# A change to a kernel

A Trainium2 kernel in Tile for eight cores. Each change is traced through the code before it is run; then its result is given, and at the end why.

## The inputs

From the reference program:

~~~python
D_MODEL = 1024
BATCH = 1
SEQ = 1024
DEPTH = 2
CTX_LEN = 256
GRID_W = 64
N_MIXERS = 2
EPS = 1e-6
FN_EXPAND = 2
FN_WIDTH = FN_EXPAND * D_MODEL
FN_GROUPS = 8
FN_GROUP_DIM = FN_WIDTH // FN_GROUPS
DN_HEADS = 8
DN_DK = 128
DN_DV = 256
DN_QK_WIDTH = DN_HEADS * DN_DK
DN_V_WIDTH = DN_HEADS * DN_DV
DN_QKV_WIDTH = 2 * DN_QK_WIDTH + DN_V_WIDTH
DN_PROJ_WIDTH = DN_QKV_WIDTH + DN_V_WIDTH + 4 * DN_HEADS
DN_CONV = 3
DN_CHUNK = 64
N_FOURIER_LAYERS = (DEPTH + 1) // 2
N_DELTA_LAYERS = DEPTH // 2
kernel_name = "hybrid_fourier_gdn_prefix_backbone"
_drawn_inputs = setup_float32
def setup_float32(seed: int = 0) -> dict:
    key = jax.random.key(0)
    ks = jax.random.split(key, 20)
    f32 = jnp.float32
    D = D_MODEL
    nrm = lambda k, shape, s: jax.random.normal(k, shape, f32) * s
    log_dt = jax.random.uniform(ks[15], (N_DELTA_LAYERS, 2, DN_HEADS), f32,
                                math.log(1e-3), math.log(1e-1))
    dt = jnp.exp(log_dt)
    return {
        "x": nrm(ks[0], (BATCH, SEQ, D), 1.0),
        "c": nrm(ks[1], (BATCH, D), 1.0),
        "ctx": nrm(ks[2], (BATCH, CTX_LEN, D), 1.0),
        "c_ctx": nrm(ks[3], (D,), 1.0),
        "mod_w": nrm(ks[4], (DEPTH, D, 3 * D), 0.5 * D ** -0.5),
        "mod_b": nrm(ks[5], (DEPTH, 3 * D), 0.01),
        "norm_g": 1.0 + nrm(ks[6], (DEPTH, D), 0.01),
        "final_g": 1.0 + nrm(ks[7], (D,), 0.01),
        "fn_w_in": nrm(ks[8], (N_FOURIER_LAYERS, D, 2 * FN_WIDTH), D ** -0.5),
        "fn_w_grp": nrm(ks[9], (N_FOURIER_LAYERS, FN_GROUPS, FN_GROUP_DIM, FN_GROUP_DIM), FN_GROUP_DIM ** -0.5),
        "fn_w_out": nrm(ks[10], (N_FOURIER_LAYERS, FN_WIDTH, D), FN_WIDTH ** -0.5),
        "dn_w_in": nrm(ks[11], (N_DELTA_LAYERS, D, DN_PROJ_WIDTH), D ** -0.5),
        "dn_conv": nrm(ks[12], (N_DELTA_LAYERS, DN_CONV, DN_CONV, DN_QKV_WIDTH), 1.0 / DN_CONV),
        "dn_a_log": jnp.log(jax.random.uniform(ks[13], (N_DELTA_LAYERS, 2, DN_HEADS), f32, 1.0, 16.0)),
        "dn_dt_bias": dt + jnp.log(-jnp.expm1(-dt)),
        "dn_norm_g": 1.0 + nrm(ks[14], (N_DELTA_LAYERS, DN_DV), 0.01),
        "dn_w_out": nrm(ks[16], (N_DELTA_LAYERS, DN_V_WIDTH, D), DN_V_WIDTH ** -0.5),
    }
def setup_float32(seed=0):
    import zlib
    import numpy as np
    out = dict(_drawn_inputs(seed))
    spreads = {}
    factors = {'ctx': 29.168,
     'c_ctx': 29.956,
     'mod_b': 5.865,
     'norm_g': 8.0,
     'final_g': 34.193,
     'dn_norm_g': 59.831}
    for name, (base, spread) in spreads.items():
        noise = np.random.default_rng([zlib.crc32(name.encode()), seed]).standard_normal(out[name].shape)
        drawn = base * np.exp(spread * noise) if base else spread * noise
        out[name] = __import__('jax').numpy.asarray(drawn.astype(out[name].dtype))
    for name, factor in factors.items():
        out[name] = (out[name] * factor).astype(out[name].dtype)
    return out
def setup_inputs():
    return {k: jnp.asarray(v).astype(jnp.bfloat16) for k, v in setup_float32(0).items()}
~~~

## The kernel

This version passes the check below. Parts that the changes do not touch are left out, as marked.

~~~python
import itertools
from contextlib import ExitStack
import ml_dtypes
import numpy as np
import concourse.bass as bass
from concourse.replica_groups import PhysicalAddress, get_dma_mask_from_physical, logical_to_physical_core_id
from concourse import mybir
from concourse.kernels.custom_comms.mesh import (
    tile_mesh_allgather_device as allgather,
    tile_mesh_alltoall_device as alltoall,
)
F32 = mybir.dt.float32
BF = mybir.dt.bfloat16
# ... lines 14 to 18 left out
EPS = 1e-6
# ... lines 20 to 28 left out
def constants():
# ... lines 30 to 37 left out
    cb = np.concatenate(
# ... lines 39 to 48 left out
    ev = 2 * np.pi * ((l * 2 * a) % 1024) / 1024
# ... lines 50 to 57 left out
class Evac:
    def __init__(self, scalar, vector):
        self.scalar, self.vector, self.a, self.d = scalar, vector, 0.0, 0.0
    def pick(self, n, eng):
        ca, cd = 190 + n / 1.2, 150 + n / 0.96
        if eng is None:
            eng = "a" if self.a + ca <= self.d + cd else "d"
# ... lines 65 to 69 left out
    def copy(self, out, in_, n, scale=None, eng=None):
        if self.pick(n, eng) == "a":
            if scale is None:
                self.scalar.copy(out, in_)
            else:
                self.scalar.activation(out, in_, AF.Copy, scale=scale)
        elif scale is None:
            self.vector.tensor_copy(out, in_)
        else:
            self.vector.tensor_scalar(out, in_, scale, None, op0=ALU.mult)
    def shift(self, out, in_, bias, n, eng=None):
        if self.pick(n, eng) == "a":
            self.scalar.activation(out, in_, AF.Identity, bias=bias)
        else:
            self.vector.tensor_scalar(out, in_, bias, None, op0=ALU.add)
class Tables:
# ... lines 86 to 90 left out
    def load(self, name):
        p = self.scalar.preload_act_table_set(name)
        for u in self.users:
            self.after(p.ins, u)
        self.cur, self.users = p.ins.name, []
    def act(self, *args, **kw):
        i = self.scalar.activation(*args, **kw)
        self.after(i.ins, self.cur)
        self.users.append(i.ins.name)
        return i
# ... lines 101 to 111 left out
def kernel(tc, ins, outs):
    nc = tc.nc
    pid = nc.sync.partition_id()
    P, T, V, S = nc.gpsimd, InOrder(tc, nc.tensor), InOrder(tc, nc.vector), InOrder(tc, nc.scalar)
    ev = Evac(S, V)
    tb = Tables(tc, S)
    load = nc.sync.dma_start
# ... lines 119 to 123 left out
    with ExitStack() as stack:
        cst = stack.enter_context(tc.sbuf_pool(name="cst", bufs=1))
        ps = stack.enter_context(tc.psum_pool(name="ps", bufs=8))
        def bank(dt=F32, tag="b"):
            return ps.tile([128, 512 if dt == F32 else 1024], dt, name=tag, tag=tag, bufs=4)
        cb = cst.tile([128, cb_np.shape[1]], BF, name="cb")
# ... lines 130 to 132 left out
        ident, ones = cb[:, 0:128], cb[:, 128:256]
# ... lines 134 to 136 left out
        eye32 = cb[:, 1026:1058]
# ... lines 138 to 153 left out
        p0 = l0.__enter__()
# ... lines 155 to 158 left out
        lnb = p0.tile([128, 160], F32, name="lnb")
        sq = p0.tile([128, 8, 160], BF, name="sq")
        xT = p0.tile([128, 8, 160], F32, name="xT")
        hT = p0.tile([128, 8, 160], F32, name="hT")
        vrow = p0.tile([128, 128], BF, name="vrow")
        xs = p0.tile([128, 2, 1024], BF, name="xs")
        load(out=cb[:, 0:128], in_=cb_d[:, 0:128])
        load(out=xs[:, 0, :], in_=ins["x"][0, bass.ds(pid * 128, 128), :])
        load(out=xs[0:32, 1, :], in_=ins["ctx"][0, bass.ds(pid * 32, 32), :])
        S.dma_start(out=vrow[0:8, :], in_=ins["c"][0].rearrange("(r p) -> r p", p=128))
        S.dma_start(out=vrow[8:16, :], in_=ins["c_ctx"][:].rearrange("(r p) -> r p", p=128))
        S.dma_start(out=vrow[16:32, :], in_=ins["norm_g"][:, :].rearrange("l (r p) -> (l r) p", p=128))
        S.dma_start(out=vrow[32:38, :], in_=ins["mod_b"][:, :].rearrange("l (r p) -> (l r) p", p=128))
        mw = [p0.tile([128, 8, 384], BF, name="mw")] * 2
        load(out=mw[0][:], in_=ins["mod_w"][0].rearrange("(k p) n -> p k n", p=128))
        w0 = p0.tile([128, 8, 2, 256], BF, name="w0")
        wi = ins["fn_w_in"][0].rearrange("(k p) n -> p k n", p=128)
        load(out=w0[:, :, 0, :], in_=wi[:, :, bass.ds(pid * 256, 256)])
        load(out=w0[:, :, 1, :], in_=wi[:, :, bass.ds(pid * 256 + 2048, 256)])
        dfc = p0.tile([128, 2, 2, 256], BF, name="dfc")
        wg = p0.tile([128, 2, 256], BF, name="wg")
        dft = p0.tile([128, 4, 2, 2, 256], BF, name="dft")
        def behind(d, first, why):
            for x in d:
                tc.add_manual_dep(x.ins, first.name, mybir.DependencyInfo(
                    mybir.DependencyClass.Sync, mybir.DependencyReason.DATA), reason=why)
        def more_loads(first):
            d = []
            d.append(load(out=dfc[:], in_=dfc_d[:, :, :, :]))
            d.append(load(out=wg[:], in_=ins["fn_w_grp"][0, 0].rearrange("(k p) n -> p k n", p=128)))
            d.append(load(out=cb[:, 128:], in_=cb_d[:, 128:]))
            d.append(load(out=dft[:].rearrange("p l a b c -> p l (a b c)"), in_=dft_d[:, :, :]))
            d.append(load(out=mw[1][:], in_=ins["mod_w"][1].rearrange("(k p) n -> p k n", p=128)))
            wo = ins["fn_w_out"][0].rearrange("(r m p) n -> p r m n", p=128, m=2)
            for mt in range(2):
                for q in range(2):
                    d.append(load(out=wo0[:, 4 * q:4 * q + 4, mt, :], in_=wo[:, 4 * q:4 * q + 4, mt, :]))
            d += [
                load(out=wab[:], in_=wd[:, :, 6144:6176]),
# ... lines 198 to 211 stand in the diff
            P.memset(wb[:], 0.0)
            P.tensor_copy(wb[:, 128:160], ident[0:32, 0:32])
            P.tensor_copy(wabf[:], wab[:])
# ... lines 215 to 221 stand in the diff
        wd = ins["dn_w_in"][0].rearrange("(k p) n -> p k n", p=128)
        cw = ins["dn_conv"][0].rearrange("a b n -> (a b) n")
        def late_loads(first):
            d = [
                load(out=mk[:], in_=mk_d[:, :, :, :]),
                load(out=ng[:], in_=ins["dn_norm_g"][0].partition_broadcast(128)),
                load(out=fg[:], in_=ins["final_g"][:].partition_broadcast(128)),
            ]
            behind(d, first, 'behind the exchange')
# ... lines 231 to 235 left out
        nT = [p0.tile([128, 8, 2, 160], BF, name=f"nT{j}") for j in range(4)]
# ... lines 237 to 239 left out
        def modulation(l):
# ... lines 241 to 245 left out
            V.tensor_tensor(ms[l][:].rearrange("p (t c) -> p t c", c=2), mb[:, 0:6].rearrange("p (t c) -> p t c", c=2),
                            vT[:, 32 + 3 * l:35 + 3 * l].unsqueeze(2).to_broadcast([128, 3, 2]), op=ALU.add)
        def modulation_in(l):
            m = moda[l][:].rearrange("p r (t c) -> p (r t) c", c=2)
            for cnd in range(2):
                V.scalar_tensor_tensor(scl[l][:, cnd, :], m[:, 8:16, cnd], 1.0, vT[:, 16 + 8 * l:24 + 8 * l],
                                       op0=ALU.add, op1=ALU.mult)
            return m
        ss = cst.tile([128, 8], F32, name="ss")
        f = p0.tile([128, 2, 1280], BF, name="f")
        junk = f
        xn = p0.tile([128, 2, 1024], BF, name="xn")
        with tc.collective(replica_groups=GROUPS, shared_outs=[t[:] for t in nT] + [moda[0][:]], sems=5) as cc:
            V.memset(ss[:], 1.0)
            S.activation(junk[:, 0, 0:512], xs[:, 0, 0:512], AF.Square, accum_out=ss[:, 0:1])
# ... lines 261 to 270 left out
            n0 = p0.tile([128, 8, 160], BF, name="n0")
            inc = []
            def send_n(j):
# ... lines 274 to 279 left out
                inc.append(cc.remote_dma_broadcast_einops(
                    nT[j][:].rearrange("p r k t -> p r (k t)"), n0[:, 2 * j:2 * j + 2, :].rearrange("p k t -> p (k t)"),
                    remote_sem=cc.sems[j], repeat="R p f -> S p R f"))
# ... lines 283 to 289 left out
            incm = cc.remote_dma_broadcast_einops(moda[0][:], ms[0][:], remote_sem=cc.sems[4], repeat="R p f -> S p R f")
# ... lines 291 to 347 left out
        for ct in range(2):
# ... lines 349 to 373 left out
        def dft_ctx(mt):
# ... lines 375 to 385 left out
            S.copy(qc[:, mt, :], cbk[:, 128:256])
            V.tensor_tensor(f[:, mt, 1024:1152], cbk[:, 0:128], qc[:, mt, :], op=ALU.subtract)
            V.tensor_tensor(f[:, mt, 1279:1152:-1], cbk[:, 1:128], qc[:, mt, 1:128], op=ALU.add)
            V.tensor_copy(f[:, mt, 1152:1153], altb[:, 1:2])
            V.tensor_copy(f[:, mt, 512:513], altb[:, 0:1])
            V.tensor_tensor(fz[mt][:, :, 128:160], f[:, mt, 1024:1280].rearrange("p (s t) -> p s t", s=8),
                            sz[:, mt, 1024:1280].rearrange("p (s t) -> p s t", s=8), op=ALU.mult)
        def dft_lat(mt):
            qb, pb = bank(), bank()
            for (dst, cs) in ((qb, 1), (pb, 0)):
                for par in range(2):
                    for lt in range(4):
                        T.matmul(dst[:, par * 256:(par + 1) * 256],
                                 lhsT=A[:, lt, par, cs * 256 + mt * 128:cs * 256 + (mt + 1) * 128],
                                 rhs=dft[:, lt, cs, par, :], start=lt == 0, stop=lt == 3)
            S.copy(qs[:, mt, :], qb[:])
# ... lines 402 to 404 left out
            V.tensor_tensor(f[:, mt, 1022:512:-2], pb[:, 1:256], qs[:, mt, 1:256], op=ALU.add)
            V.tensor_tensor(f[:, mt, 1023:512:-2], pb[:, 256:512], qs[:, mt, 256:512], op=ALU.add)
            for a in (0, 4):
                V.tensor_tensor(fz[mt][:, a:a + 4, 0:128], f[:, mt, 128 * a:128 * a + 512].rearrange("p (s t) -> p s t", t=128),
                                sz[:, mt, 128 * a:128 * a + 512].rearrange("p (s t) -> p s t", t=128), op=ALU.mult)
        modulation(1)
        allgather(tc, moda[1][:], ms[1][:], "R p f -> S p R f", replica_groups=GROUPS)
        with tc.collective(replica_groups=GROUPS, shared_outs=[fa[0][:], fa[1][:]], sems=2) as cc:
            incs = []
            for mt in range(2):
                dft_ctx(mt)
                dft_lat(mt)
                incs.append(cc.remote_dma_broadcast_einops(fa[mt][:], fz[mt][:], remote_sem=cc.sems[mt],
                                                           rearrange="R P S F -> S P R F"))
                if mt == 0:
                    z_job(2, 1)
                    z_job(0, 1)
# ... lines 422 to 436 stand in the diff
                        T.transpose(tp[:, 128:160], xs[0:32, 1, k * 128:(k + 1) * 128], ident[0:32, 0:32])
                        ev.copy(xT[:, k, :], tp[:, 0:160], 160, eng="a")
            for mt in range(2):
                cc.wait_inc(cc.sems[mt], incs[mt], acquire=[fa[mt][:]])
# ... lines 441 to 444 left out
        for mt in range(2):
            for k in ((4, 5, 6, 7, 0, 1, 2, 3), range(8))[mt]:
# ... lines 447 to 449 left out
                if mt:
                    for cnd, a, e in ((0, 0, 128), (1, 128, 160)):
                        V.scalar_tensor_tensor(hT[:, k, a:e], ob[k][:, a:e], m0[:, 16 + k, cnd:cnd + 1], xT[:, k, a:e],
                                               op0=ALU.mult, op1=ALU.add)
                    S.activation(sq[:, k, :], hT[:, k, :], AF.Square)
                    S.activation(hs[:, k, 0:128], hT[:, k, 0:128], AF.Copy, scale=scl[1][:, 0, k:k + 1])
                    V.tensor_scalar(hs[:, k, 128:160], hT[:, k, 128:160], scl[1][:, 1, k:k + 1], None, op0=ALU.mult)
        ssb = bank()
        T.strict = True
        for k in range(8):
            T.matmul(ssb[:, 0:160], lhsT=ones, rhs=sq[:, k, :], start=k == 0, stop=k == 7)
        bab = p0.tile([1, 64], F32, name="bab")
        bk = cst.tile([128, 6, 2], F32, name="bk")
# ... lines 463 to 468 left out
        rs_ins = nc.cur_bb.bb.instructions[-1].name
        b = bank(tag="f")
        for ct in range(6):
# ... lines 472 to 481 left out
        for h in range(2):
# ... lines 483 to 485 left out
            tb.after(S.copy(htok[:, h * 512:(h + 1) * 512], b[:]).ins, rs_ins)
# ... lines 487 to 495 left out
        held = V.tensor_copy(abs_[0:32, :, 4:8], b[0:32, 32:64].rearrange("p (x h) -> p h x", h=8)).ins.name
        bz = cst.tile([1, 256], BF, name="bz")
        b = bank(tag="f")
        for m in range(2):
            T.matmul(b[0:1, m * 128:(m + 1) * 128], lhsT=bk[:, 4 + m, 0:1], rhs=identf, start=True, stop=True)
        S.copy(bz[:], b[0:1, 0:256])
        T.strict = False
        l0.__exit__(None, None, None)
        p1 = stack.enter_context(tc.sbuf_pool(name="l1", bufs=1, reuse_waits="tile"))
        lm = tc.sbuf_pool(name="lm", bufs=1, reuse_waits="tile")
        pm = lm.__enter__()
        pa = stack.enter_context(tc.sbuf_pool(name="la", bufs=1, side="right", reuse_waits="tile"))
        lc = tc.sbuf_pool(name="lc", bufs=1, side="right", reuse_waits="tile")
        nA = [pa.tile([128, 8, 2, 160], BF, name=f"nA{j}") for j in range(4)]
        with tc.collective(replica_groups=GROUPS, shared_outs=[t[:] for t in nA] + [abr[:]], sems=5) as cc:
            def gather(j):
                return cc.remote_dma_broadcast_einops(
                    nA[j][:].rearrange("p r k t -> p r (k t)"), nsend[:, 2 * j:2 * j + 2, :].rearrange("p k t -> p (k t)"),
                    remote_sem=cc.sems[j], repeat="R p f -> S p R f")
            incs = [gather(0)]
            inca = cc.remote_dma_broadcast_einops(abr[:], abs_[:], remote_sem=cc.sems[4], rearrange="R P S F -> S P R F")
            incs += [gather(j) for j in range(1, 4)]
            trigger = nc.cur_bb.bb.instructions[-1]
            cc.wait_inc(cc.sems[0], incs[0], acquire=[nA[0][:]])
            cc.wait_inc(cc.sems[4], inca, acquire=[abr[:]])
            for j in range(1, 4):
                cc.wait_inc(cc.sems[j], incs[j], acquire=[nA[j][:]])
        late_loads(trigger)
        pc = lc.__enter__()
# ... lines 525 to 539 stand in the diff
        for i_ in (P.memset(xb[:], 0.0),
                   P.tensor_copy(Tn[:].rearrange("p a b c -> p (a b) c"), ident.unsqueeze(1).to_broadcast([128, 20, 128])),
                   P.tensor_copy(Tt[:].rearrange("p a b c -> p (a b) c"), ident.unsqueeze(1).to_broadcast([128, 20, 128]))):
            tb.after(i_.ins, trigger.name)
        def rhs_tok(k, blk):
            if blk < 2:
                return nA[k // 2][:, 4 * blk:4 * blk + 4, k % 2, 0:128]
            return nA[k // 2][:, :, k % 2, 128:160]
        def project_mm(b, ct, blk, k):
            T.matmul(b[:, 0:512 if blk < 2 else 256], lhsT=w1[:, k, ct * 128:(ct + 1) * 128], rhs=rhs_tok(k, blk),
# ... lines 550 to 580 stand in the diff
        def weave(main, fill, ratio):
            owed = 0.0
            for cost in main:
                owed += cost * ratio
                while owed > 0:
# ... lines 586 to 597 left out
        T.strict = True
# ... lines 599 to 615 left out
        for d in range(2):
            V.tensor_scalar(x4[:, d, :], ab[:, :, d], ea[:, 2 + d:3 + d], None, op0=ALU.add)
            V.tensor_scalar(x4[:, 2 + d, :], ab[:, :, 2 + d], -1.0, None, op0=ALU.mult)
        S.activation(sp[:], x4[:], AF.Abs)
        tb.act(sp[:], sp[:], AF.Exp, scale=-1.0)
        tb.act(sp[:], sp[:], AF.Ln, bias=1.0)
        V.scalar_tensor_tensor(sp[:], x4[:], 0.0, sp[:], op0=ALU.max, op1=ALU.add)
# ... lines 623 to 625 left out
        for d in range(2):
            V.tensor_scalar(gate[:, d, :], sp[:, d, :], ea[:, d:d + 1], -1.0, op0=ALU.mult, op1=ALU.mult)
        V.tensor_copy(ghl[:, 0, :, :], gate[:])
        V.tensor_tensor(ghl[:, 1, :, :], gate[:], ghl[:, 0, :, :], op=ALU.subtract)
        tb.act(beta[:], sp[:, 2:4, :], AF.Exp, scale=-1.0)
        ET = pm.tile([128, 2, 10, 128], BF, name="ET")
        groups = [(n0, n, d) for (n0, n) in ((0, 4), (4, 4), (8, 2)) for d in range(2)]
        chunk = [list(range(10)), [1, 0] + list(range(9, 1, -1))]
        def decay(gs):
            for (n0, n, d) in gs:
                b = bank(tag="f")
                o = b[:, 0:n * 128].rearrange("p (c i) -> p c i", c=n)
                T.matmul(o, lhsT=ident, rhs=neg[d].unsqueeze(1).to_broadcast([128, n, 128]), start=True, stop=False)
                for j in range(n):
                    c = chunk[d][n0 + j]
# ... lines 641 to 653 stand in the diff
        cum = bank(tag="f")
        for d in range(2):
            for j, m in enumerate((2 * d, 2 * d + 1, 4)):
                T.matmul(cum[:, (3 * d + j) * 10:(3 * d + j) * 10 + 10], lhsT=cf[:, m * 128:(m + 1) * 128], rhs=gate[:, d, :],
                         start=True, stop=True)
        cg = cst.tile([128, 2, 10], F32, name="cg")
        V.tensor_copy(cg[:], cum[:, 0:60].rearrange("p (d x c) -> p d x c", d=2, x=3)[:, :, 0, :])
        ex = cst.tile([128, 2, 3, 10], F32, name="ex")
        tb.act(ex[:].rearrange("p a b c -> p (a b c)"), cum[:, 0:60], AF.Exp)
        decay(groups[0:2])
# ... lines 664 to 669 stand in the diff
            for d in range(2):
                c = chunk[d][n_]
                P.tensor_scalar(dgx[:, d, n_, :], ident, ex[:, d, 2, c:c + 1], None, op0=ALU.mult)
# ... lines 673 to 688 stand in the diff
        where = [{c: n_ for n_, c in enumerate(chunk[d])} for d in range(2)]
        rk2 = cst.tile([128, 10], F32, name="rk2")
        ncc = cst.tile([128, 2, 10], F32, name="ncc")
        kcs = cst.tile([128, 2, 10], F32, name="kcs")
        def v_job(ct, blk, tag, eng):
            b = bank(tag=tag)
            for k in range(8):
                project_mm(b, ct, blk, k)
                if k == 3:
# ... lines 698 to 758 stand in the diff
        run(v_job(2, 2, "b", "d"))
        run(v_job(2, 0, "b", "d"))
        run(kconv)
        first = key_grams()
        def advance(n):
            for _ in range(n):
                next(first, None)
        advance(10)
        V.tensor_tensor(kcs[:], ncc[:], ex[:, :, 1, :], op=ALU.mult)
        y0 = cst.tile([128, 10], F32, name="y0")
        tn_ = cst.tile([128, 10], F32, name="tn_")
        def key_norms():
            I32 = mybir.dt.int32
            V.tensor_scalar(tn_[:].bitcast(I32), ssk[:, 0:10].bitcast(I32), 1, None, op0=ALU.arith_shift_right)
            V.tensor_scalar(y0[:].bitcast(I32), tn_[:].bitcast(I32), -1, 0x5F3759DF, op0=ALU.mult, op1=ALU.add)
            yield 0
            for _ in range(3):
                V.tensor_tensor(tn_[:], y0[:], y0[:], op=ALU.mult)
                yield 0
                V.tensor_tensor(tn_[:], tn_[:], ssk[:, 0:10], op=ALU.mult)
                yield 0
                V.tensor_scalar(tn_[:], tn_[:], -0.5, 1.5, op0=ALU.mult, op1=ALU.add)
                yield 0
                V.tensor_tensor(y0[:], y0[:], tn_[:], op=ALU.mult)
                yield 0
            V.scalar_tensor_tensor(nk[:], y0[:], -1.0, ssk[:, 0:10], op0=ALU.mult, op1=ALU.mult)
# ... lines 785 to 792 left out
        def solve_level(g, lv):
            n0, n, d = groups[g]
            tn, tt = Tn[:, d, n0:n0 + n, :], Tt[:, d, n0:n0 + n, :]
            x = xb[:, d, n0:n0 + n, :]
            b = bank()
            for j in range(n):
                rhs = sel1(ident, 0, d) if lv == 0 else sel1(Tn[:, d, n0 + j, :], lv, d)
                T.matmul(b[:, j * 64:(j + 1) * 64], lhsT=apk[:, d, n0 + j, 0, :], rhs=rhs, start=True, stop=True)
            if lv == 0:
                V.copy_predicated(sel(tn, 0, d), mask(d, 0, n), half(b, 0, n, 0))
                V.copy_predicated(sel(tt, 0, 1 - d), mask(1 - d, 0, n), sel(apk[:, d, n0:n0 + n, 0, :], 0, 1 - d))
                return
            S.copy(sel(x, lv, d), half(b, 0, n, lv))
            yield n * 35
            y = bank()
            for j in range(n):
                T.matmul(y[:, j * 64:(j + 1) * 64], lhsT=Tt[:, d, n0 + j, :], rhs=sel1(x[:, j, :], lv, d), start=True, stop=True)
            if lv < 6:
                for j in range(n):
                    T.matmul(y[:, 256 + j * 64:256 + (j + 1) * 64], lhsT=x[:, j, :], rhs=sel1(Tt[:, d, n0 + j, :], lv, 1 - d),
# ... lines 813 to 815 left out
            else:
                r, q = (64, 0) if d == 0 else (0, 64)
                ev.copy(tn[r:r + 64, :, q:q + 64], y[r:r + 64, 0:n * 64].rearrange("p (c i) -> p c i", c=n), n * 64)
            yield n * 70
        def solve(slots):
            for slot in slots:
                act = []
                for g in range(6):
                    lv = slot - 2 * (g // 2)
                    if 0 <= lv < 7:
                        act.append(solve_level(g, lv))
                while act:
                    live = []
                    for a in act:
                        if slot == 1:
                            advance(4)
                        c = next(a, None)
                        if c is not None:
# ... lines 834 to 852 stand in the diff
                for d in range(2):
                    c = chunk[d][n_]
# ... lines 855 to 870 stand in the diff
                b = bank(tag="f")
                for k in range(8):
                    T.matmul(b[:, 0:256], lhsT=nA[k // 2][:, r, k % 2, 0:128], rhs=w1[:, k, 512:768], start=k == 0, stop=False)
                    if k == 3:
                        yield 525
                T.matmul(b[:, 0:256], lhsT=ones[0:1, :], rhs=bz[0:1, :], start=False, stop=True)
                tb.act(zg[:, r, :], b[:, 0:256], AF.Silu)
                V.tensor_tensor(zg[:, r, :], zg[:, r, :], ng[:], op=ALU.mult)
                yield 600
        def gate_row():
            for h in range(2):
                b = bank(tag="f")
                for k in range(4):
                    T.matmul(b[:, k * 128:(k + 1) * 128], lhsT=m1[:, 16 + 4 * h + k, 0:1].to_broadcast([128, 128]), rhs=identf,
# ... lines 885 to 890 stand in the diff
            advance(99)
            v1 = itertools.chain(*(v_job(3, blk, "f", "a") for blk in (2, 0, 1)))
            z = gating((3, 4, 2, 5))
            small = itertools.chain(key_norms(), query_decay())
            def beside(g, skip, v, n):
                for i, cost in enumerate(g):
                    yield cost
                    next(small, None) if small_on[0] else None
                    if i >= skip and n:
                        yield next(v)
                        n -= 1
                for _ in range(n):
                    yield next(v)
# ... lines 904 to 918 stand in the diff
        left = list(fill)
        print("left", sum(left))
        run(fill)
        lc.__exit__(None, None, None)
        pb = stack.enter_context(tc.sbuf_pool(name="lb", bufs=1, side="right", reuse_waits="tile"))
# ... lines 924 to 930 stand in the diff
        sso = cst.tile([128, 8], F32, name="sso")
        so = cst.tile([128, 8], F32, name="so")
        fo = cst.tile([128, 8], F32, name="fo")
        bo = cst.tile([128, 8], F32, name="bo")
        V.tensor_scalar(bo[:], ssk[:, 12:20], 128 * EPS, None, op0=ALU.mult)
        oj = cst.tile([128, 256], BF, name="oj")
        yT = p1.tile([128, 8, 2, 128], BF, name="yT")
        def op_hg(n_):
            o = 0 if n_ >= 2 else 128
            b = bank(tag="f")
            for d in range(2):
                T.matmul(b[:, 256 * d + o:256 * d + 256], lhsT=Tn[:, d, n_, :],
                         rhs=apk[:, d, n_, 1 + o // 128:3, :].rearrange("p a b -> p (a b)"), start=True, stop=True)
            ev.copy(hg[:, :, n_, o:256], b[:].rearrange("p (d x) -> p d x", d=2)[:, :, o:256], 512 - 2 * o)
        def op_nm(n_):
            o = 0 if n_ >= 2 else 128
            b = bank(tag="f")
            for d in range(2):
                c = chunk[d][n_]
                T.matmul(b[:, 256 * d + o:256 * d + 256], lhsT=ek[:, d, n_, :], rhs=hg[:, d, n_, o:256], start=True, stop=False)
                if c >= 2:
                    T.matmul(b[:, 256 * d:256 * d + 128], lhsT=qtok[:, c - 2, :], rhs=dge[:, d, c - 2, :], start=False, stop=False)
                T.matmul(b[:, 256 * d + 128:256 * d + 256], lhsT=ident, rhs=dgx[:, d, n_, :], start=False, stop=True)
            ev.copy(nm[:, :, n_, o:256], b[:].rearrange("p (d x) -> p d x", d=2)[:, :, o:256], 512 - 2 * o)
        def op_state(n_, d):
            c = chunk[d][n_]
            b = bank()
            T.matmul(b[:, 0:256], lhsT=hg[:, d, n_, 128:256], rhs=vn[:, c, :], start=True, stop=n_ == 0)
            if n_:
                T.matmul(b[:, 0:256], lhsT=nm[:, d, n_, 128:256], rhs=st[:, d, n_ - 1, :], start=False, stop=True)
            ev.copy(st[:, d, n_, :], b[:, 0:256], 256, eng="a" if d else "d")
        ys = {}
        last_yt = [None]
        def op_out(r):
# ... lines 965 to 967 left out
            for d in range(2):
                n_ = where[d][c]
# ... lines 970 to 1022 left out
        pe = stack.enter_context(tc.sbuf_pool(name="le", bufs=1, reuse_waits="tile"))
# ... lines 1024 to 1029 left out
        for h in range(4):
            cs = slice(h * 256, (h + 1) * 256)
# ... lines 1032 to 1044 left out
        with tc.collective(replica_groups=GROUPS, shared_outs=[every[:]], sems=4) as cc:
            for h in range(4):
                cs = slice(h * 256, (h + 1) * 256)
# ... lines 1048 to 1051 left out
            for arm in tc.SwitchCoreId([mybir.EngineType.Pool], n=128):
# ... lines 1053 to 1057 left out
                for h in range(4):
                    cs = slice(h * 256, (h + 1) * 256)
                    cc.remote_dma(every[:, me, cs], fin[:, cs], remote_sem=cc.sems[h], pid=to.pnc, routing_id=to.rid,
                                  dma_engine_mask=mask[me])
                if me == 0:
                    for h in range(4):
                        cs = slice(h * 256, (h + 1) * 256)
                        cc.wait_inc(cc.sems[h], sum(m.bit_count() for m in mask), acquire=[every[:, :, cs]])
        for h in range(4):
            cs = slice(h * 256, (h + 1) * 256)
            nc.sync.dma_start(out=outs[0][0][:, cs].rearrange("(r p) n -> p r n", p=128), in_=every[:, :, cs])
~~~

## The check

Each version is built for the chip and then run in the instruction-level simulator with its race detector on. The run must end, and the outputs must be finite and agree with the reference within bounds. A version can fail by a data race, a semaphore race, a deadlock, NaN or inf, wrong values, a read of memory that it has not written, or a refusal by the build. The simulator fills memory that was never written with NaN and refuses most reads of bytes that still belong to an earlier tile. Tile gives a tile its slot at its first write; tiles of one tag take their slots in the order in which the code first writes them, while other ready work may be reordered; a deadlock over slots is found when the kernel is built.

## Change 1, to the kernel above

~~~diff
--- before.py
+++ after.py
@@ -198,14 +198,15 @@
                 load(out=al[:, 0:2], in_=ins["dn_a_log"][0, :, 0].partition_broadcast(128)),
                 load(out=al[:, 2:4], in_=ins["dn_dt_bias"][0, :, 0].partition_broadcast(128)),
                 load(out=crow[0:9, :], in_=cw[:, bass.ds(pid * 128 + 1024, 128)]),
-                load(out=crow[9:18, :], in_=cw[:, bass.ds(pid * 128, 128)]),
-                load(out=crow[18:27, :], in_=cw[:, bass.ds(pid * 256 + 2048, 128)]),
-                load(out=crow[27:36, :], in_=cw[:, bass.ds(pid * 256 + 2176, 128)]),
                 load(out=w1[:, :, 0:128], in_=wd[:, :, bass.ds(pid * 128 + 1024, 128)]),
                 load(out=w1[:, :, 128:256], in_=wd[:, :, bass.ds(pid * 128, 128)]),
                 load(out=w1[:, :, 256:512], in_=wd[:, :, bass.ds(pid * 256 + 2048, 256)]),
                 load(out=w1[:, :, 512:768], in_=wd[:, :, bass.ds(pid * 256 + 4096, 256)]),
             ]
+            for ct, col in enumerate((pid * 128, pid * 256 + 2048, pid * 256 + 2176)):
+                for j in range(4):
+                    d.append(load(out=crow2[12 * ct + 3 * j:12 * ct + 3 * j + 3, :].rearrange("y (x c) -> y x c", x=3),
+                                  in_=ins["dn_conv"][0][:, :, bass.ds(col + 32 * j, 32)]))
             behind(d, first, 'behind the gather')
             for n_, m in enumerate((512, 256, 640, 384, 128, 0)):
                 P.tensor_copy(cf[:, n_ * 128:(n_ + 1) * 128], cb[:, m:m + 128])
@@ -215,7 +216,8 @@
         w1 = cst.tile([128, 8, 768], BF, name="w1")
         wab = cst.tile([128, 8, 32], BF, name="wab")
         wabf = p0.tile([128, 8, 32], F32, name="wabf")
-        crow = p0.tile([36, 128], BF, name="crow")
+        crow = p0.tile([9, 128], BF, name="crow")
+        crow2 = p0.tile([36, 96], BF, name="crow2")
         al = cst.tile([128, 4], BF, name="al")
         ng = cst.tile([128, 256], BF, name="ng")
         fg = cst.tile([128, 1024], BF, name="fg")
@@ -422,15 +424,20 @@
                     z_job(1, 1)
                     tb.load(LOGEXP)
                     tapb = bank(BF, "f")
-                    T.transpose(tapb[:, 0:36], crow[:], ident[0:36, 0:36])
-                    taps = cst.tile([128, 36], F32, name="taps")
-                    V.tensor_copy(taps[:], tapb[:, 0:36])
-                    dg = cst.tile([128, 36, 32], BF, name="dg")
+                    T.transpose(tapb[:, 0:9], crow[:], ident[0:9, 0:9])
+                    T.transpose(tapb[0:96, 16:52], crow2[:], ident[0:36, 0:36])
+                    taps = cst.tile([128, 52], F32, name="taps")
+                    V.tensor_copy(taps[:, 0:9], tapb[:, 0:9])
+                    V.tensor_copy(taps[0:96, 16:52], tapb[0:96, 16:52])
+                    dg = cst.tile([128, 9, 128], BF, name="dg")
+                    sw = cst.tile([96, 36, 32], BF, name="sw")
+                    for i in range(9):
+                        V.tensor_scalar(dg[:, i, :], ident, taps[:, i:i + 1], None, op0=ALU.mult)
                     for i in range(36):
                         if i % 3 == 2:
-                            S.activation(dg[:, i, :], eye32, AF.Copy, scale=taps[:, i:i + 1])
+                            S.activation(sw[:, i, :], eye32[0:96, :], AF.Copy, scale=taps[0:96, 16 + i:17 + i])
                         else:
-                            V.tensor_scalar(dg[:, i, :], eye32, taps[:, i:i + 1], None, op0=ALU.mult)
+                            V.tensor_scalar(sw[:, i, :], eye32[0:96, :], taps[0:96, 16 + i:17 + i], None, op0=ALU.mult)
                     for k in range(8):
                         tp = bank(BF, "f")
                         T.transpose(tp[:, 0:128], xs[:, 0, k * 128:(k + 1) * 128], ident)
@@ -525,15 +532,17 @@
         ea = cst.tile([128, 4], F32, name="ea")
         V.tensor_copy(ea[:, 2:4], al[:, 2:4])
         tb.act(ea[:, 0:2], al[:, 0:2], AF.Exp)
-        pad = pc.tile([128, 2, 18, 66], BF, name="pad")
-        padc = pc.tile([128, 2, 258], BF, name="padc")
-        for r in (0, 17):
-            V.memset(pad[:, :, r, :], 0.0)
-        for c in (0, 65):
-            V.memset(pad[:, :, :, c], 0.0)
-        for c in (0, 257):
-            V.memset(padc[:, :, c], 0.0)
-        kq = pm.tile([128, 4, 4, 384], BF, name="kq")
+        pad = pc.tile([128, 2, 1446], BF, name="pad")
+        stk = pc.tile([96, 4, 1444], BF, name="stk")
+        plat = [pad[:, a, 0:1188].rearrange("p (r c) -> p r c", c=66) for a in range(2)]
+        for a in range(2):
+            for r in (0, 17):
+                V.memset(plat[a][:, r, :], 0.0)
+            for c in (0, 65):
+                V.memset(plat[a][:, :, c], 0.0)
+            for c in (1188, 1445):
+                V.memset(pad[:, a, c:c + 1], 0.0)
+        kq = pm.tile([128, 4, 1280], BF, name="kq")
         Tn = pm.tile([128, 2, 10, 128], BF, name="Tn")
         Tt = pm.tile([128, 2, 10, 128], BF, name="Tt")
         xb = pm.tile([128, 2, 10, 128], BF, name="xb")
@@ -550,31 +559,39 @@
                      start=k == 0, stop=k == 7)
         def project_out(b, ct, blk, eng):
             if blk < 2:
-                ev.shift(pad[:, ct % 2, 1 + 8 * blk:9 + 8 * blk, 1:65], b[:].rearrange("p (r c) -> p r c", c=64),
+                ev.shift(plat[ct % 2][:, 1 + 8 * blk:9 + 8 * blk, 1:65], b[:].rearrange("p (r c) -> p r c", c=64),
                          bk[:, ct, 0:1], 512, eng=eng)
             else:
-                ev.shift(padc[:, ct % 2, 1:257], b[:, 0:256], bk[:, ct, 1:2], 256, eng=eng)
-        def conv(ct, tag="f"):
-            bs = [bank(tag=tag) for _ in range(4)]
-            steps = [(tap, 0) for tap in range(9)] + [(3 + dx, 1) for dx in range(3) if ct != 1]
-            for tap, is_ctx in steps:
-                dy, dx = tap // 3, tap % 3
-                for i in range(4):
-                    for j in range(4):
-                        src, o = slice(32 * i, 32 * i + 32), slice(32 * j, 32 * j + 32)
-                        if is_ctx:
-                            T.matmul(bs[i][o, 256:384], lhsT=dg[src, ct * 9 + tap, :],
-                                     rhs=padc[src, ct % 2, 128 * (j % 2) + dx:128 * (j % 2) + dx + 128],
-                                     start=dx == 0, stop=dx == 2, tile_position=(32 * i, 32 * j))
-                        else:
-                            T.matmul(bs[i][o, 0:256], lhsT=dg[src, ct * 9 + tap, :],
-                                     rhs=pad[src, ct % 2, 4 * j + dy:4 * j + dy + 4, dx:dx + 64],
-                                     start=tap == 0, stop=tap == 8, tile_position=(32 * i, 32 * j))
-            n = 256 if ct == 1 else 384
-            yield 1300 if ct == 1 else 1500
-            for i in range(4):
-                tb.act(kq[:, ct, i, 0:n], bs[i][:, 0:n], AF.Silu)
-                yield 500
+                ev.shift(pad[:, ct % 2, 1189:1445], b[:, 0:256], bk[:, ct, 1:2], 256, eng=eng)
+        def stack3(ct):
+            n = 1186 if ct == 1 else 1444
+            for dx in range(3):
+                for j in range(4):
+                    load(out=stk[32 * dx:32 * dx + 32, j, 0:n], in_=pad[32 * j:32 * j + 32, ct % 2, dx:dx + n])
+        def conv(ct):
+            bs = {blk: bank(tag="f") for blk in ((0, 1) if ct == 1 else (2, 0, 1))}
+            for blk, b in bs.items():
+                if ct == 0:
+                    for tap in range(9) if blk < 2 else range(3, 6):
+                        dy, dx = tap // 3, tap % 3
+                        rhs = plat[0][:, 8 * blk + dy:8 * blk + dy + 8, dx:dx + 64] if blk < 2 else pad[:, 0, 1188 + dx:1444 + dx]
+                        T.matmul(b[:, 0:512 if blk < 2 else 256], lhsT=dg[:, tap, :], rhs=rhs, start=tap == (0 if blk < 2 else 3),
+                                 stop=tap == (8 if blk < 2 else 5))
+                else:
+                    for dy in range(3) if blk < 2 else (1,):
+                        for j in range(4):
+                            if blk < 2:
+                                rhs = stk[:, j, (8 * blk + dy) * 66:(8 * blk + dy + 8) * 66].rearrange("p (r c) -> p r c", c=66)[:, :, 0:64]
+                            else:
+                                rhs = stk[:, j, 1188:1444]
+                            T.matmul(b[32 * j:32 * j + 32, 0:512 if blk < 2 else 256], lhsT=sw[:, 12 * (ct - 1) + 3 * j + dy, :],
+                                     rhs=rhs, start=dy == (0 if blk < 2 else 1), stop=dy == (2 if blk < 2 else 1),
+                                     tile_position=(0, 32 * j))
+            yield 1800 if ct == 1 else 2150
+            for blk, b in bs.items():
+                n, o = (512, 256 + 512 * blk) if blk < 2 else (256, 0)
+                tb.act(kq[:, ct, o:o + n], b[:, 0:n], AF.Silu)
+                yield 600
         def run(g):
             for _ in g:
                 pass
@@ -641,13 +658,13 @@
                     for hl in range(2):
                         T.matmul(b[:, j * 128:(j + 1) * 128], lhsT=ghl[:, hl, d, c:c + 1].to_broadcast([128, 128]), rhs=Rb[d],
                                  start=False, stop=hl == 1 and j == n - 1)
-                df = pc.tile([128, n, 128], F32, name="df", tag=f"df{n}", bufs=2)
+                df = pc.tile([128, 4, 128], F32, name="df", tag="df", bufs=2)
                 cs = cg[:, d, chunk[d][n0]:chunk[d][n0] + n] if chunk[d][n0 + 1] > chunk[d][n0] else None
                 for a, m in ([(0, n)] if cs is not None else [(0, 2), (2, 2)] if n0 == 0 else [(0, n)]):
                     c0 = chunk[d][n0 + a]
                     g = cg[:, d, c0:c0 + m] if d == 0 else (cg[:, d, c0:c0 - m:-1] if c0 >= m else cg[:, d, c0::-1])
                     V.tensor_tensor(df[:, a:a + m, :], o[:, a:a + m, :], g.unsqueeze(2).to_broadcast([128, m, 128]), op=ALU.subtract)
-                tb.act(ET[:, d, n0:n0 + n, :], df[:], AF.Exp)
+                tb.act(ET[:, d, n0:n0 + n, :], df[:, 0:n, :], AF.Exp)
         for piece in (1, 2):
             for j in kjobs + qjobs:
                 project_piece(j, piece)
@@ -664,6 +681,7 @@
         for j in kjobs + qjobs:
             project_piece(j, 3)
         decay(groups[2:])
+        stack3(1)
         dge = pm.tile([128, 2, 8, 128], BF, name="dge")
         dgx = pm.tile([128, 2, 10, 128], BF, name="dgx")
         for n_ in range(10):
@@ -673,16 +691,17 @@
                 if c >= 2:
                     P.tensor_scalar(dge[:, d, c - 2, :], ident, ex[:, d, 0, c:c + 1], None, op0=ALU.mult)
         tb.load(SILU)
-        kconv = conv(0, "f")
+        kconv = conv(0)
         next(kconv)
         T.strict = False
         first_conv = nc.cur_bb.bb.instructions[-1]
         ssk = cst.tile([128, 20], F32, name="ssk")
-        sq2 = pm.tile([128, 4, 384], BF, name="sq2")
+        sq2 = pm.tile([128, 1280], BF, name="sq2")
+        onec = cb[:, 128:129]
         apk = pm.tile([128, 2, 10, 3, 128], BF, name="apk")
         ek = pm.tile([128, 2, 10, 128], BF, name="ek")
         qtok = pm.tile([128, 8, 128], BF, name="qtok")
-        pg = pm.tile([128, 4, 256], BF, name="pg")
+        pg = pm.tile([128, 8, 128], BF, name="pg")
         tok = pm.tile([128, 10, 128], BF, name="tok")
         vn = p1.tile([128, 10, 256], BF, name="vn")
         zg = p1.tile([128, 8, 256], BF, name="zg")
@@ -698,61 +717,56 @@
                     yield 1050 if blk < 2 else 525
             project_out(b, ct, blk, eng)
             yield 1050 if blk < 2 else 525
-        def gram_mms(bs, ct):
-            for x in range(2 if ct else 3):
-                for i in range(4):
-                    for j in (range(4) if x < 2 else (0, 3)):
-                        r, t = slice(32 * j, 32 * j + 32), slice(128 * x, 128 * x + 128)
-                        T.matmul(bs[j][:, t], lhsT=kq[r, 0, i, t], rhs=kq[r, ct, i, t], start=i == 0, stop=i == 3,
-                                 tile_position=(32 * j, 0))
-        def norm_mms(bs, ct):
-            for x in range(2 if ct else 3):
-                for i in range(4):
-                    for j in (range(4) if x < 2 else (0, 3)):
-                        r, t = slice(32 * j, 32 * j + 32), slice(128 * x, 128 * x + 128)
-                        T.matmul(bs[j][:, 384 + x:385 + x], lhsT=sq2[r, i, t], rhs=ones[r, 0:1], start=i == 0, stop=i == 3,
-                                 tile_position=(32 * j, 0))
-            for j in range(4):
-                V.tensor_scalar(ssk[:, 10 * ct + 2 + 2 * j:10 * ct + 4 + 2 * j], bs[j][:, 384:386], EPS, None, op0=ALU.add)
+        def squares(ct, c0, c1):
+            V.tensor_tensor(sq2[:, c0 * 128:c1 * 128], kq[:, ct, c0 * 128:c1 * 128], kq[:, ct, c0 * 128:c1 * 128], op=ALU.mult)
+        def norms(ct, c0, tag):
+            b = bank(tag=tag)
+            for c in range(c0, 10):
+                T.matmul(b[:, c:c + 1], lhsT=sq2[:, c * 128:(c + 1) * 128], rhs=onec, start=True, stop=True)
+            V.tensor_scalar(ssk[:, 10 * ct + c0:10 * ct + 10], b[:, c0:10], EPS, None, op0=ALU.add)
+        def gram(b, i, ct, c):
+            T.matmul(b[:, i * 128:(i + 1) * 128], lhsT=kq[:, 0, c * 128:(c + 1) * 128], rhs=kq[:, ct, c * 128:(c + 1) * 128],
+                     start=True, stop=True)
         def key_grams():
-            for i in range(4):
-                V.tensor_tensor(sq2[:, i, :], kq[:, 0, i, :], kq[:, 0, i, :], op=ALU.mult)
-            bs = [bank(tag="f") for _ in range(4)]
-            gram_mms(bs, 0)
-            norm_mms(bs, 0)
-            run(v_job(2, 1, "b", "a"))
-            for c, j in ((0, 0), (1, 3)):
-                V.tensor_scalar(ssk[:, c:c + 1], bs[j][:, 386:387], EPS, None, op0=ALU.add)
+            for c0, c1 in ((0, 2), (2, 6), (6, 10)):
+                squares(0, c0, c1)
+            norms(0, 0, "b")
             V.reciprocal(rk2[:], ssk[:, 0:10])
             for d in range(2):
                 V.scalar_tensor_tensor(ncc[:, d, :], beta[:, d, :], -1.0, rk2[:], op0=ALU.mult, op1=ALU.mult)
-            for c, ds in ((0, (0, 1)), (2, (0,)), (3, (0,)), (1, (0, 1)), (9, (1,)), (8, (1,)), (2, (1,)), (3, (1,)), (4, (0,)),
-                          (5, (0,)), (6, (0, 1)), (7, (0, 1)), (5, (1,)), (4, (1,)), (8, (0,)), (9, (0,))):
-                b = bs[(c - 2) // 2][:, 128 * (c % 2):128 * (c % 2) + 128] if c >= 2 else bs[3 * c][:, 256:384]
+            at = {}
+            for cs in ((0, 1, 2, 3), (9, 8, 4, 5), (6, 7)):
+                b = bank(tag="f")
+                for i, c in enumerate(cs):
+                    gram(b, i, 0, c)
+                    at[c] = b[:, i * 128:(i + 1) * 128]
+            run(v_job(2, 1, "b", "a"))
+            for c, ds in ((0, (0, 1)), (1, (0, 1)), (2, (0,)), (3, (0,)), (9, (1,)), (8, (1,)), (2, (1,)), (3, (1,)), (4, (0,)),
+                          (5, (0,)), (7, (1,)), (6, (1,)), (5, (1,)), (4, (1,)), (6, (0,)), (7, (0,)), (8, (0,)), (9, (0,))):
                 for d in ds:
-                    V.scalar_tensor_tensor(apk[:, d, where[d][c], 0, :], b, ncc[:, d, c:c + 1], ET[:, d, where[d][c], :],
+                    V.scalar_tensor_tensor(apk[:, d, where[d][c], 0, :], at[c], ncc[:, d, c:c + 1], ET[:, d, where[d][c], :],
                                            op0=ALU.mult, op1=ALU.mult)
                     yield
         def query_grams():
-            bs = [bank(tag="f") for _ in range(4)]
-            gram_mms(bs, 1)
-            yield 800
-            for j in (0, 3, 1, 2):
-                S.copy(pg[:, j, :], bs[j][:, 0:256])
-                yield 400
+            for h in range(2):
+                b = bank(tag="f")
+                for i in range(4):
+                    gram(b, i, 1, 2 + 4 * h + i)
+                yield 300
+                S.copy(pg[:, 4 * h:4 * h + 4, :].rearrange("p a b -> p (a b)"), b[:])
+                yield 300
         def query_decay():
             for c in (2, 9, 3, 8, 4, 7, 5, 6):
                 for d in range(2):
-                    V.scalar_tensor_tensor(apk[:, d, where[d][c], 1, :], pg[:, (c - 2) // 2, 128 * (c % 2):128 * (c % 2) + 128],
-                                           ncc[:, d, c:c + 1], ET[:, d, where[d][c], :], op0=ALU.mult, op1=ALU.mult)
+                    V.scalar_tensor_tensor(apk[:, d, where[d][c], 1, :], pg[:, c - 2, :], ncc[:, d, c:c + 1],
+                                           ET[:, d, where[d][c], :], op0=ALU.mult, op1=ALU.mult)
                     yield 0
         def query_norms():
-            for i in range(4):
-                V.tensor_tensor(sq2[:, i, 0:256], kq[:, 1, i, 0:256], kq[:, 1, i, 0:256], op=ALU.mult)
-                yield 100
-            yield 300
-            norm_mms([bank(tag="f") for _ in range(4)], 1)
-            yield 100
+            for c in (2, 6):
+                squares(1, c, c + 4)
+                yield 200
+            norms(1, 2, "f")
+            yield 200
         nk = cst.tile([128, 10], F32, name="nk")
         for e in (T, V, S):
             e.strict = True
@@ -834,19 +848,14 @@
                             live.append(a)
                             yield c
                     act = live
-        parts = [(2, 0, range(0, 2)), (0, 2, range(2, 10, 2)), (1, 3, range(3, 10, 2))]
+        parts = [(0, 2), (2, 6), (6, 10)]
         def tokens(ct):
-            for x, c0, cs in parts[ct:]:
-                n = len(cs)
-                chs = slice(c0, c0 + 2 if n == 2 else 10, 1 if n == 2 else 2)
+            for c0, c1 in parts[ct:]:
                 b = bank(BF, "f")
-                for i in range(4):
-                    T.transpose(b[:, i * 128:(i + 1) * 128], kq[:, ct, i, 128 * x:128 * x + 128], ident)
-                view = b[:, 0:512].rearrange("p (i j c) -> p j i c", i=4, j=4)
-                if ct == 0:
-                    S.copy(tok[:, chs, :].rearrange("p j (i c) -> p j i c", i=4), view[:, 0:n, :, :])
-                else:
-                    S.copy(qtok[:, c0 - 2:8:2, :].rearrange("p j (i c) -> p j i c", i=4), view)
+                for c in range(c0, c1):
+                    T.transpose(b[:, (c - c0) * 128:(c - c0 + 1) * 128], kq[:, ct, c * 128:(c + 1) * 128], ident)
+                dst = tok[:, c0:c1, :] if ct == 0 else qtok[:, c0 - 2:c1 - 2, :]
+                S.copy(dst.rearrange("p a b -> p (a b)"), b[:, 0:128 * (c1 - c0)])
                 yield 264
         def scaled_keys():
             for n_ in range(10):
@@ -855,16 +864,16 @@
                     P.tensor_scalar(apk[:, d, n_, 2, :], tok[:, c, :], kcs[:, d, c:c + 1], None, op0=ALU.mult)
                     P.tensor_scalar(ek[:, d, n_, :], tok[:, c, :], ex[:, d, 0, c:c + 1], None, op0=ALU.mult)
         def value_tokens():
-            for x, c0, cs in parts:
+            for c0, c1 in parts:
                 b = bank(BF, "f")
-                for ct in range(2):
-                    for i in range(4):
-                        T.transpose(b[:, ct * 512 + i * 128:ct * 512 + (i + 1) * 128], kq[:, 2 + ct, i, 128 * x:128 * x + 128], ident)
-                    yield 264
-                view = b[:].rearrange("p (t j c) -> p t j c", t=8, j=4)
-                for j, c in enumerate(cs):
-                    out, in_ = vn[:, c, :].rearrange("p (t c) -> p t c", c=32), view[:, :, j, :]
-                    S.activation(out, in_, AF.Copy, scale=nk[:, c:c + 1])
+                for c in range(c0, c1):
+                    for j in range(2):
+                        o = (c - c0) * 256 + j * 128
+                        T.transpose(b[:, o:o + 128], kq[:, 2 + j, c * 128:(c + 1) * 128], ident)
+                    if c % 2:
+                        yield 264
+                for c in range(c0, c1):
+                    S.activation(vn[:, c, :], b[:, (c - c0) * 256:(c - c0 + 1) * 256], AF.Copy, scale=nk[:, c:c + 1])
                     yield 200
         def gating(rs):
             for r in rs:
@@ -885,6 +894,7 @@
                              start=True, stop=True)
                     yield 260
                 S.copy(gtr[:, h * 512:(h + 1) * 512], b[:])
+        last = [None]
         def early():
             yield from tokens(0)
             scaled_keys()
@@ -904,15 +914,18 @@
                     next(small, None) if small_on[0] else None
             small_on = [False]
             yield from beside(conv(1), 1, v1, 4)
-            yield from beside(query_grams(), 1, v1, 2)
+            stack3(2)
+            yield from beside(query_grams(), 0, v1, 2)
             small_on[0] = True
-            yield from beside(conv(2), 1, z, 3)
-            yield from beside(tokens(1), 0, z, 1)
-            yield from beside(conv(3), 1, z, 4)
-            yield from beside(gate_row(), 99, z, 0)
-            yield from value_tokens()
+            yield from beside(tokens(1), 0, z, 2)
+            yield from beside(conv(2), 1, z, 2)
+            stack3(3)
+            last[0] = nc.cur_bb.bb.instructions[-1]
+            yield from beside(gate_row(), 0, z, 4)
+            yield from conv(3)
             for _ in small:
                 pass
+            yield from value_tokens()
             yield from query_norms()
         fill = early()
         weave(solve(range(7)), fill, 2.7)
@@ -924,7 +937,7 @@
         wo1 = [pb.tile([128, 11, 1024], BF, name="wo1a"), p1.tile([128, 5, 1024], BF, name="wo1b")]
         wl = [load(out=wo1[1][:], in_=ins["dn_w_out"][0, 11 * 128:, :].rearrange("(k p) n -> p k n", p=128)),
               load(out=wo1[0][:], in_=ins["dn_w_out"][0, 0:11 * 128, :].rearrange("(k p) n -> p k n", p=128))]
-        behind(wl, first_conv, "behind the gather")
+        behind(wl, last[0], "behind the exchanges")
         hg = p1.tile([128, 2, 10, 256], BF, name="hg")
         nm = p1.tile([128, 2, 10, 256], BF, name="nm")
         st = p1.tile([128, 2, 10, 256], BF, name="st")
~~~

### Trace

1. Hunks in order.
 - more_loads: three `crow` loads become twelve loads into `crow2` [36,96].
 - `crow` shrinks to 9 rows.
 - Taps: `tapb` columns 0:9 and 16:52, `taps` [128,52], `dg` [128,9,128], new `sw` [96,36,32].
 - `pad` becomes flat [128,2,1446], new `stk` [96,4,1444], `kq` [128,4,1280].
 - `project_out`, new `stack3`, new `conv`.
 - `df` gets one tag with two slots.
 - `stack3(1)` is called after the decays.
 - `sq2`, `pg`, `onec`, and the norm and gram functions over whole chunks.
 - `tokens` and `value_tokens` by chunk; the order inside `early`.
 - `behind(wl, last[0], ...)`.

2. Tap loads. `crow2[12 * ct + 3 * j:..+3, :]` viewed as y (x c) is [3,3,32], and the source `[:, :, ds(col+32j, 32)]` is [3,3,32]. First trip rows 0:3; middle (ct=1, j=2) rows 18:21; last (2,3) rows 33:36. All 36 rows and 96 columns are filled. Row 12ct+3j+dy, column 32dx+c. `crow2` is created before more_loads can be traced with it, and the DMA may start on any partition.

3. Tap transposes. Is the odd count of 9 harmful? The Trainium skill's PSUM page says a 2-byte transpose writes pairs of slots, with a lone last slot paired with zero. Column 9 becomes zero, while the next transpose starts at column 16 and has an even count of 36. `taps[:, 0:9]` and `taps[0:96, 16:52]` are copied out, and later reads use columns 0..8 and rows 0:96 of 16..51. No unwritten tap is read.

4. Weights. `sw[:, i, :]` is `eye32[0:96]` times a per-partition tap. For i=12(ct-1)+3j+dy, row 32dx+c holds tap (dy,dx) of channel 32j+c on its diagonal. This assumes eye32 repeats a 32-identity in each quadrant, as the removed `dg[src, ...]` use needed too. Output, input and scalar all start at partition 0, so no quadrant mismatch arises. `dg` is the diagonal 128×128 form for K.

5. Padding. plat covers 0:1188, which is 18 rows of 66; rows 0 and 17 and columns 0 and 65 are zeroed. Context occupies 1189:1445, with zeros at 1188 and 1445. Every byte of `pad[:, a]` is written, except the context of a=1 while it holds Q.

6. Does `stack3(1)` read that gap? n=1186, so dx=2 ends at 1188, inside the plat. For ct 2 and 3, n=1444 and dx=2 ends at 1446, the full width. The destination covers partitions 0:96 for each j.

7. Does conv(1) read past 1186 in `stk`? The slice for blk=1, dy=2 runs to (8+2+8)*66=1188, but `[:, :, 0:64]` stops at 17*66+63=1185. The two unwritten columns stay outside the access. Context for ct 2,3 reads 1188:1444, all written.

8. Who fills pad before each stack?
 - Q pieces go through `project_piece(j, 3)` before `stack3(1)`; its body is left out.
 - V half ct=2: `v_job(2, 2)` and `v_job(2, 0)` run before `run(kconv)`, and `v_job(2, 1)` runs inside key_grams, all before `stack3(2)`. They overwrite `pad[:, 0]` only after `next(kconv)` has emitted all conv(0) matmuls.
 - V half ct=3: v1 has three jobs of two yields, six. conv(1) takes 4 and query_grams takes 2, and `project_out` precedes each last yield, so `pad[:, 1]` is complete before `stack3(3)`. The first v1 write follows `stack3(1)` in code, so Tile sees the WAR.

9. `stk` has one buffer. stack3(2) follows the matmuls of conv(1); stack3(3) follows those of conv(2); conv(3) follows stack3(3). DMA-to-PE and PE-to-DMA edges go through one tile, so Tile generates the waits. Their queue does not order the writes of these twelve DMAs, but the twelve destinations of one call are disjoint.

10. Convolution matmuls. For ct≥1, lhsT is [96,32], rhs N is 512 or 256, output partitions 32j:32j+32 with `tile_position=(0, 32 * j)`. The row matches SBUF start 0 and the column matches the PSUM start. 512 fp32 fill exactly one bank. Could interleaved j groups clear one another's bits? `first_mm` clears bank × written quadrant, and each j has its own quadrant; only one row tile is used, so the row-tile collision does not apply. For ct=0 one group at a time covers the bank; the context group starts at tap 3 and stops at tap 5. The Trainium skill does not list K=96 as a separate case, but its tensor page only asks that the positions match the starts.

11. Layout of `kq`. Context lands at 0:256, latents at 256+512*blk, so chunk c is c*128:(c+1)*128, with channels on partitions. For ct=1, chunks 0 and 1 are unwritten; readers use 2..9 (`squares(1, 2, 6)`, `squares(1, 6, 10)`, gram with 2+4h+i, `parts[1:]`). `norms(1, 2, "f")` writes ssk[12:20], which `bo` reads. None touches the gap.

12. Grams. Each matmul has start and stop set, four per bank; a later `start` clears bits but not data, and nothing accumulates afterwards. K=128 channels replaces four K=32 sums. `onec` is a column of the ones block.

13. key_grams sequence. The ds tuples give 20 yields, d=0 and d=1 each covering 0..9. `advance(10)` emits d=0 chunks 0,1,2,3 and d=1 chunks 0,1,9,8,2,3. Slot 0 needs d=0 0..3 and d=1 chunk[1][0:4]=1,0,9,8: present. Slot 1 makes 2 generators × 3 resumptions × 4 = 24 advances, enough for the other 10 before slot 2 wants them.

14. Can "f" banks lock? conv(0) holds three and its activations are emitted before key_grams, whose norms use "b". key_grams holds three; the first is finished after ten yields, leaving room for tokens(0). conv(2) holds three while gating takes the fourth; conv(1) holds two. gate_row holds one beside gating. The old code took four at a time. No cycle appears.

15. df. Two slots; the third decay writer waits for the first Exp, which depends only on its own subtraction. `df[:, 0:n, :]` is read only where written.

16. z and small. gating over four r values has eight yields; the takes are 2, 2 and 4. query_decay reads `pg` once small_on is set, after query_grams. `nk` is complete by the end of `for _ in small`, before value_tokens reads it. value_tokens fills 4×256=1024 bf16 columns, one bank.

17. Last loads. `last[0]` is the final stack3(3) DMA, set before `list(fill)` ends. `wl` waits on that DMA; the tile release of lc makes wo1a also wait for conv(3). That DMA waits on conv(2) and pad, not on wl, so the sync queue has no cycle.

18. Space. lc's printed tiles total 5784+11552+2*2048=21432 bytes, where pb later puts wo1a, 22528 bytes, on the same side. lm shrinks by 2048+512 bytes; cst grows by 2304+64. The full total is hidden in omitted lines, but the large new tile mostly uses room pb needs anyway.

19. Weighing. No definite fault was found. The riskiest new access is the strided `stk` read after a 1186-column copy, closed by `[:, :, 0:64]`, which ends at 1185. The remaining doubts are hidden space and the K=96 tile form. The forecast is a pass.

Verdict before the run: it passes the check (chance of passing: 84 in 100).

### Result

The version passed the check.

## Why change 1 passed

A near version read memory that it had not written, or went out of bounds:

~~~text
concourse.bass_interp.WorkerFailure: Worker process crashed during simulation: 1 (exit code 1), 2 (exit code 1), 3 (exit code 1), 4 (exit code 1), 5 (exit code 1), 7 (exit code 1), 8 (exit code 1)
Worker 1 raised RuntimeError: Attempt to read data for sbuf tensor pad_1098 (id: 82) accessed memory that's potentially conflicting with
- ws1_292 (line 303, id: 58)
(The other workers' errors are in this exception's `raised`, and on stderr.)
~~~

From that version to this one:

~~~diff
--- before.py
+++ after.py
@@ -565,7 +565,8 @@
                 ev.shift(pad[:, ct % 2, 1189:1445], b[:, 0:256], bk[:, ct, 1:2], 256, eng=eng)
         def stack3(ct):
+            n = 1186 if ct == 1 else 1444
             for dx in range(3):
                 for j in range(4):
-                    load(out=stk[32 * dx:32 * dx + 32, j, :], in_=pad[32 * j:32 * j + 32, ct % 2, dx:dx + 1444])
+                    load(out=stk[32 * dx:32 * dx + 32, j, 0:n], in_=pad[32 * j:32 * j + 32, ct % 2, dx:dx + n])
         def conv(ct):
             bs = {blk: bank(tag="f") for blk in ((0, 1) if ct == 1 else (2, 0, 1))}
~~~

The weak point is the Q half of `pad`. `pad = pc.tile([128, 2, 1446], BF, name="pad")` reserves context columns 1189 to 1444 in both halves. For `ct == 1`, nothing printed fills them before `stack3(1)`: conv(1) takes only blocks `(0, 1)`, and the first `project_out` for ct 3 runs later, through `v1`. The memsets cover only the plat borders and columns 1188 and 1445.

The line that protects this is `n = 1186 if ct == 1 else 1444`. With it, the three shifted copies read 0:1186, 1:1187 and 2:1188, all inside the plat's 1188 columns.

The near version copied `dx:dx + 1444` for every `ct`, so its copies for Q covered the gap. Its message names a read of `pad_1098` that conflicts with `ws1_292`, an earlier tile whose bytes were never overwritten. The message does not name the reading instruction, but only the `ct == 1` copies differ between the two versions, so it is a `stack3(1)` load.

The shortening leaves columns 1186 onward of `stk` unwritten for Q. conv(1) does not touch them, because `[:, :, 0:64]` ends its last row at 17*66+63 = 1185. ct 2 and 3 have their context written before their copies. The deciding rule, that the simulator refuses most reads of bytes that still belong to an earlier tile, this load's among them, comes from the check's description and the message.

The trace in hindsight. Steps 5, 6 and 7 decided it: the unwritten Q context, the copy that stops at 1188, and the last element read at 1185. No step that bears on this proved false; in step 12, "four per bank" is a slip, since the third bank of key grams holds two, `(6, 7)`. The counts agree with the code: 20 yields, 24 advances, 21432 and 22528 bytes, eight gating takes and six `v1` takes. Step 4 assumed the layout of `eye32`, and step 8 rested on the unprinted body of `project_piece`. Step 18 could not form the whole space total. The pass settles that space suffices, that the build accepts the 96-row tile, and that the tap layout gives the right values. How a 96-row matmul behaves on a chip is not run.

To carry over. When a padded buffer shared by several streams is copied at full width, check for each stream which columns were written before its copy, and that every later read of the copy stays within the part copied.
